# A change to a kernel

A Trainium2 kernel in raw Bass. Each change is traced through the code before it is run; then its result is given, and at the end why.

## The inputs

From the reference program:

~~~python
D_MODEL = 1024
BATCH = 1
SEQ = 1024
DEPTH = 1
POOL_WINDOWS = (2, 4, 8, 16)
N_POOL_GROUPS = len(POOL_WINDOWS)
POOL_WIDTH = D_MODEL
POOL_GROUP = POOL_WIDTH // N_POOL_GROUPS
HEAD_DIM = 64
N_Q_HEADS = D_MODEL // HEAD_DIM
N_KV_HEADS = 2
GQA_GROUP = N_Q_HEADS // N_KV_HEADS
WINDOW = 128
BLOCK = 128
ROPE_DIM = HEAD_DIM // 4
ROPE_THETA = 500000.0
Q_WIDTH = N_Q_HEADS * HEAD_DIM
KV_WIDTH = N_KV_HEADS * HEAD_DIM
D_FF = 2816
CONV_WIDTH = 3
EPS = 1e-6
IN_WIDTH = POOL_WIDTH + Q_WIDTH + 2 * KV_WIDTH + 2 * D_MODEL
DEPTH_2 = 2
CTX_LEN = 256
GRID_W = 64
Q_BLOCK = 128
ROPE_THETA_2 = 10000.0
NORM_EPS = 1e-6
N_MIXERS = 2
GQA_HEADS = 16
GQA_KV_HEADS = 4
GQA_GROUP_2 = GQA_HEADS // GQA_KV_HEADS
GQA_HEAD_DIM = 64
GQA_WIDTH = GQA_HEADS * GQA_HEAD_DIM
GQA_KV_WIDTH = GQA_KV_HEADS * GQA_HEAD_DIM
GQA_IN_COLS = 2 * GQA_KV_WIDTH + 2 * GQA_WIDTH
GQA_CTX_COLS = 2 * GQA_KV_WIDTH
MLA_HEADS = 16
MLA_NOPE = 64
MLA_ROPE = 32
MLA_V = 64
MLA_Q_LORA = 384
def setup_inputs(seed=0):
    out = dict(first_inputs(seed))
    for name, value in second_inputs(seed + 1).items():
        if name != "x":
            out[name + "_2"] = value
    return out
def setup_inputs(seed=0):
    import zlib
    import numpy as np
    out = dict(_drawn_inputs(seed))
    spreads = {}
    factors = {'b_gate': 2.956,
     'q_norm': 8.0,
     'k_norm': 8.0,
     'sinks': 8.0,
     'conv_b': 4.179,
     'ctx_2': 8.0,
     'c_ctx_2': 4.734,
     'l0_b_mod_2': 8.0,
     'l0_norm_2': 8.0,
     'l0_q_norm_2': 8.0,
     'l0_k_norm_2': 8.0,
     'l1_b_mod_2': 8.0,
     'l1_norm_2': 8.0,
     'l1_kv_a_norm_2': 8.0,
     'l1_q_a_norm_2': 8.0,
     'l1_w_q_b_2': 5.495,
     'l1_q_norm_2': 8.0,
     'l1_k_nope_norm_2': 8.0,
     'l1_k_rope_norm_2': 8.0}
    for name, (base, spread) in spreads.items():
        noise = np.random.default_rng([zlib.crc32(name.encode()), seed]).standard_normal(out[name].shape)
        drawn = base * np.exp(spread * noise) if base else spread * noise
        out[name] = __import__('jax').numpy.asarray(drawn.astype(out[name].dtype))
    for name, factor in factors.items():
        out[name] = (out[name] * factor).astype(out[name].dtype)
    return out
~~~

## The kernel

This version passes the check below. Parts that the changes do not touch are left out, as marked.

~~~python
from contextlib import ExitStack
import numpy as np
import concourse.bass as bass
from concourse import mybir
F32 = mybir.dt.float32
R32 = mybir.dt.float32r
I32 = mybir.dt.int32
ALU = mybir.AluOpType
ACT = mybir.ActivationFunctionType
AX = mybir.AxisListType
P = 128
D = 1024
KT = D // P
S = 1024
CTX = 256
N = S + CTX
C = 512
# ... lines 18 to 22 left out
PAD = 16
MASKED = -1e30
LN_EXP = "natural_log_exp_and_others"
CHUNKS_X = [(0, C), (C, C)]
CHUNKS_ALL = [(0, C), (C, C), (S, CTX)]
# ... lines 28 to 59 left out
        self.name, self.array, self.first, self.panels, self.cols, upp = spec
# ... lines 61 to 70 left out
STREAM = {s.name: s for s in STREAMS}
for _i, _s in enumerate(STREAMS):
    _s.next = STREAMS[_i + 1] if _i + 1 < len(STREAMS) else None
# ... lines 74 to 76 left out
def mixed_program(nc, A, out):
    ctx = ExitStack()
    with ctx:
        def sem(name):
            return ctx.enter_context(nc.semaphore(name))
        def dram(name, shape):
            return nc.dram_tensor(name, shape, F32, kind="Internal").ap()
        class Scope:
            def __init__(self):
                self.stack = ExitStack()
            def sb(self, name, shape, dt=F32, side="left"):
                return self.stack.enter_context(nc.sbuf_tensor(name, shape, dt, side=side))
# ... lines 89 to 95 left out
        ident = base.sb("ident", [P, P], R32)
# ... lines 97 to 103 left out
        PBX = ctx.enter_context(nc.psum_tensor("PBX", [P, 3 * C], F32))
        PB = [PBX[:, b * C:b * C + C] for b in range(3)]
        PMX = ctx.enter_context(nc.psum_tensor("PMX", [P, 3 * C], F32))
        PD = [ctx.enter_context(nc.psum_tensor(f"PD{b}", [P, C], F32)) for b in range(2)]
# ... lines 108 to 126 left out
        def end_phase(eng, name, wait=True):
# ... lines 128 to 131 left out
        def wait_phase(eng, k, on_pe=True):
# ... lines 133 to 135 left out
        def pairs(eng, count, body, peel=False):
# ... lines 137 to 160 left out
        def split_hi(act, st, s, pair, used, idx, cols=None):
# ... lines 162 to 165 left out
            act.activation(w_hi[s][:, 0:cols], w_stage[s][:, 0:cols], ACT.Copy).then_inc(w_hi_done, 1)
# ... lines 167 to 182 left out
        def split_stream(pool, st, norm=None, beside=None, without_last=False):
# ... lines 184 to 387 left out
        norm_sems = [sem(f"norm_{x}") for x in ("squares", "sum", "rsqrt", "scaled", "hi", "lo")]
        norms_before = [0, 0]
        class Norm:
            def __init__(self, name, scope, chunks, gain, shift, HH, HL, src, first=0, kt=KT, dim=D, ring=4):
# ... lines 392 to 397 left out
                self.sq, self.acc, self.rs, self.t, self.hi, self.lo = norm_sems
# ... lines 399 to 401 left out
            def act(self, act, loaded=None):
# ... lines 403 to 415 left out
                for ci, (o, n) in enumerate(self.chunks):
                    ahead = list(range(kt)) if ci + 1 < len(self.chunks) else []
# ... lines 418 to 423 left out
                    act.activation(r, SIDE[ci % 2][:, 0:n], ACT.Ln, bias=EPS, scale=1.0 / self.dim).then_inc(self.rs, 1)
                    act.wait_ge(self.rs, 2 * (self.c0 + ci) + 1)
                    act.activation(r, r, ACT.Exp, scale=-0.5).then_inc(self.rs, 1)
                    for k in range(kt):
                        j = ci * kt + k
                        act.wait_ge(self.t, self.j0 + j + 1)
                        act.activation(self.HH[:, k, o:o + n], self.T[j % 2][:, 0:n], ACT.Identity,
                                       bias=self.shift(k, ci)).then_inc(self.hi, 1)
                        if ahead and k % 2 == 0:
                            square(ci + 1, ahead.pop(0))
            def pe(self, pe):
                for ci, (o, n) in enumerate(self.chunks):
                    if ci >= 2:
                        pe.wait_ge(self.rs, 2 * (self.c0 + ci) - 2)
                    elif ci == 0 and self.c0:
                        pe.wait_ge(self.rs, 2 * self.c0)
                    for k in range(self.kt):
                        j = ci * self.kt + k
                        pe.wait_ge(self.sq, self.j0 + j + 1)
                        pe.matmul(SIDE[ci % 2][:, 0:n], ones[:, :].bitcast(F32), self.SQ[j % self.RING][:, 0:n],
                                  start=(k == 0), stop=(k == self.kt - 1)).then_inc(self.acc, 1)
            def ready(self, pe):
                return lambda c, k: pe.wait_ge(self.lo, self.j0 + c * self.kt + k + 1)
            def dve(self, dve):
                for ci, (o, n) in enumerate(self.chunks):
                    dve.wait_ge(self.rs, 2 * (self.c0 + ci) + 2)
                    def low(k):
                        j = ci * self.kt + k
                        dve.wait_ge(self.hi, self.j0 + j + 1)
# ... lines 453 to 467 left out
        ahead_sems = [sem(f"ahead_{x}") for x in ("squares", "added", "sums", "rsqrt", "scaled", "hi", "lo")]
        ahead_before = [0, 0, 1]
        class NormAhead:
            def __init__(self, st, chunks, gain, shift, T, pool_adds=None):
# ... lines 472 to 475 left out
                self.sq, self.acc, self.sum, self.rs, self.t, self.hi, self.lo = ahead_sems
# ... lines 477 to 501 left out
            def begin(self, eng):
                if self.a0 == 1:
                    eng.sem_inc(self.acc, 1)
                eng.wait_ge(units_done, self.st.u0)
                eng.memset(ACC[:, :], 0.0).then_inc(self.acc, 1)
# ... lines 507 to 519 left out
            def act_rsqrt(self, act, c):
# ... lines 521 to 523 left out
                act.activation(r, SIDE[c % 2][:, 0:n], ACT.Ln, bias=EPS, scale=1.0 / D).then_inc(self.rs, 1)
                act.wait_ge(self.rs, 2 * (self.c0 + c) + 1)
                act.activation(r, r, ACT.Exp, scale=-0.5).then_inc(self.rs, 1)
            def act(self, act):
                for c, (o, n) in enumerate(self.chunks):
                    for k in range(KT):
                        j = self.j0 + c * KT + k
                        act.wait_ge(self.t, j + 1)
                        act.activation(self.HH[:, k, o:o + n], self.T[k % 2][:, 0:n], ACT.Identity,
                                       bias=self.shift(k, c)).then_inc(self.hi, 1)
# ... lines 534 to 546 left out
            def dve(self, dve, begun=0):
                for c, (o, n) in enumerate(self.chunks):
                    def low(k):
                        j = self.j0 + c * KT + k
                        dve.wait_ge(self.hi, j + 1)
# ... lines 552 to 561 left out
        class NormBeside(NormAhead):
            def pool_ctx(self, pool, i):
                for t in range(2):
                    pool.wait_ge(self.sq, i * 2 + (self.j0 + t + 1))
                    pool.wait_ge(self.acc, i * 2 + (self.a0 + t + 1))
                    pool.tensor_tensor(ACC[:, S:N], ACC[:, S:N], SQ[t][:, 0:CTX], ALU.add).then_inc(self.acc, 1)
# ... lines 568 to 640 left out
        UP, SA, SB = [pool_scope.sb(f"pool_{x}", [P, PAD + S]) for x in ("u", "sa", "sb")]
# ... lines 642 to 669 left out
        def pool_act(act):
            st, sp_ = STREAM["u"], STREAM["pool"]
            def mixed(u):
                act.wait_ge(units_done, sp_.u0 + u + 1)
                tile = u // 2
                act.activation(MIX[:, tile, (u % 2) * C:(u % 2) * C + C], BANK[u % 4], ACT.Copy,
                               scale=vec("pool_scale", tile)).then_inc(unit_evac, 1)
            for j in range(8):
                if j:
                    act.wait_ge(pool_res, j)
                for c in range(2):
                    u = 2 * j + c
                    act.wait_ge(units_done, st.u0 + u + 1)
                    act.activation(UP[:, PAD + c * C:PAD + c * C + C], BANK[u % 4], ACT.Copy).then_inc(unit_evac, 1)
# ... lines 684 to 693 left out
        def pool_dve(dve):
# ... lines 695 to 699 left out
            for j in range(8):
                g = j // 2
                dve.wait_ge(unit_evac, EVAC_CREDIT + STREAM["u"].u0 + 2 * j + 2)
                src, dst, other, lo = UP, SA, SB, 0
                for d in range(g + 1):
# ... lines 705 to 710 left out
                    src, dst, other = dst, other, dst
# ... lines 712 to 731 left out
        class Heads:
# ... lines 733 to 741 left out
            def act_raw(self, act, j, b, ps, n):
# ... lines 743 to 745 left out
                act.activation(self.b.ZG[b][0:r, 0:n], ps, ACT.Copy, scale=self.gain).then_inc(self.evacuated, 1)
# ... lines 747 to 765 left out
            def act_scale(self, act, j, b, n):
                act.wait_ge(self.mean, j + (self.j0 + 1))
                r = self.b.RS[b][0:self.rows, 0:n]
                act.activation(r, SIDE[b][0:self.rows, 0:n], ACT.Ln, bias=EPS, scale=1.0 / self.dim).then_inc(self.rs, 1)
                act.wait_ge(self.rs, j * 2 + (2 * self.j0 + 1))
                act.activation(r, r, ACT.Exp, scale=-0.5).then_inc(self.rs, 1)
# ... lines 772 to 827 left out
        def lagged(eng, st, U, begin, finish, finish_first=False, after=None):
# ... lines 829 to 878 left out
        def heads_sp(sp, hd, st, chunks, stores, per_panel=1):
            units = body_units(st, chunks, per_panel)
            U = len(units)
            def body(i, last):
                load_next(sp, st, i, last)
                for u, (s, m, c, o, n) in enumerate(units):
                    rows, hi, lo = stores(i, s, m, o, n)
# ... lines 886 to 890 left out
        class Values:
            def __init__(self, name, scope, width):
# ... lines 893 to 895 left out
                self.hi, self.stored = sem(f"{name}_hi"), [sem(f"{name}_stored{b}") for b in range(2)]
            def units(self, tiles, panels):
                return [(s, t) for s in range(panels) for t in range(tiles)]
            def pe(self, pe, st, first, panels, tiles, u_first, HH, HL, kt, banks):
                for j, (s, t) in enumerate(self.units(tiles, panels)):
                    slot = (first + s) % 2
                    if t == 0:
                        pe.wait_ge(w_split, SPLIT_CREDIT + st.p0 + first + s + 1)
                    unit_begin(pe, st.u0 + u_first + j, banks)
                    ps = BANK[(u_first + j) % banks][:, 0:self.width]
                    for k in range(kt):
                        w = slice(k * self.width, (k + 1) * self.width)
                        tok = slice(t * P, (t + 1) * P)
                        mm = split3(pe, ps, HH[:, k, tok], HL[:, k, tok], w_hi[slot][:, w], w_lo[slot][:, w],
                                    k == 0, k == kt - 1)
                    mm.then_inc(units_done, 1)
            def act(self, act, st, panels, tiles, u_first, banks):
                for j, _ in enumerate(self.units(tiles, panels)):
# ... lines 914 to 916 left out
                    act.activation(self.VH[j % 2][:, :], BANK[(u_first + j) % banks][:, 0:self.width], ACT.Copy).then_inc(self.hi, 1)
            def dve(self, dve, st, panels, tiles, u_first, banks):
                for j, _ in enumerate(self.units(tiles, panels)):
                    dve.wait_ge(self.hi, j + 1)
# ... lines 921 to 1016 left out
        B = P
# ... lines 1018 to 1051 left out
        X = x_scope.sb("X", [P, KT, N], side="right")
# ... lines 1053 to 1078 left out
        def swa_sp(sp):
# ... lines 1080 to 1082 left out
            def load_kv(g):
                if g:
                    sp.wait_ge(a1["scores"], HALF)
                    sp.wait_ge(a1["pv"], HALF)
                r = slice(64 * g, 64 * g + 64)
                for dst, src in ((swa_K1[0:64, :], kh_d[r, 0:S]), (swa_K1[64:128, :], kl_d[r, 0:S]),
# ... lines 1089 to 1091 left out
                    sp.dma_start(dst.bitcast(F32), src).then_inc(a1["kv"], 16)
# ... lines 1093 to 1131 left out
        def swa_pe(pe):
# ... lines 1133 to 1159 left out
            def bcast(K):
                pe.wait_ge(a1["diag"], K + 1)
                if K:
                    pe.wait_ge(a1["row"], K)
                pe.matmul(swa_BC, ones[:, :], swa_D[K % 2][:, :, :], start=True, stop=True).then_inc(a1["bcast"], 1)
            def scores(K):
# ... lines 1166 to 1168 left out
                pe.wait_ge(a1["row"], K + (2 if t < 7 else 1))
                if K >= 2:
                    pe.wait_ge(a1["exp"], K - 1)
# ... lines 1172 to 1175 left out
                pe.matmul(s, ident[:, :], swa_MT[:, :, 0:m], start=False, stop=True).then_inc(a1["scores"], 1)
            def values(K):
# ... lines 1178 to 1183 left out
                for x, (kt_, b, at) in enumerate(parts):
                    ph, pl = swa_PH[b % 4][:, :, at:at + B], swa_PL[b % 4][:, :, at:at + B]
# ... lines 1186 to 1188 left out
                mm.then_inc(a1["pv"], 1)
# ... lines 1190 to 1226 left out
        def swa_act(act):
            act.preload_act_table_set(LN_EXP)
            sc = 64 ** -0.5
            def gate(m):
                p, attn, c = gate_kind(m)
                z = swa_Z[m % 2][:, :]
                dst = swa_G[p % 2][:, c * C:c * C + C] if attn else z
                act.wait_ge(unit_evac, EVAC_CREDIT + GATES.u0 + m + 1)
                act.activation(z, z, ACT.Exp, scale=-1.0).then_inc(a1["gate_link"], 1)
# ... lines 1236 to 1240 left out
                act.activation(dst, z, ACT.Exp, scale=-1.0).then_inc(a1["gate"], 1)
            def row(K):
                p, t = K // 8, K % 8
                q = p % 2
                act.wait_ge(a1["bcast"], K + 1)
                if t == 0:
                    act.wait_ge(a1_q[q], 96 * (p // 2 + 1))
                if K >= 8:
                    act.wait_ge(a1["den"], K // 2 - 3)
                bc = swa_BC.rearrange("p (h s) -> p h s", h=2)
                act.activation(swa_Q2[q][64:65, :, t * B:(t + 1) * B], bc[64:65], ACT.Copy).then_inc(a1["link"], 1)
                es = swa_ES[(K // 2) % 4][64:128, K % 2]
                for h in range(2):
                    at = VEC_AT["sinks"] + 2 * p + h
                    act.activation(es[:, h, :], bc[64:128, h, :], ACT.Exp, scale=sc, bias=VEC[64:128, at:at + 1])\
                       .then_inc(a1["row"] if h else a1["link"], 1)
            def probs(K):
# ... lines 1258 to 1262 left out
                act.activation(swa_PF[K % 2][:, :, 0:m], s, ACT.Exp, scale=sc).then_inc(a1["exp"], 1)
                if K >= 3:
                    act.wait_ge(a1["pv"], K - 2)
                act.wait_ge(a1["exp"], K + 1)
                act.activation(swa_PH[K % 4][:, :, 0:m], swa_PF[K % 2][:, :, 0:m], ACT.Copy).then_inc(a1["hi"], 1)
            def rden(f):
# ... lines 1269 to 1273 left out
                act.activation(swa_RD[f][0:64], swa_RD[f][0:64], ACT.Exp, scale=-1.0).then_inc(a1["rden"], 1)
            def act_tail():
# ... lines 1276 to 1279 left out
                act.wait_ge(a1["pv"], STEPS)
# ... lines 1281 to 1310 left out
        def swa_pool(pool):
# ... lines 1312 to 1325 left out
            for K in range(STEPS):
# ... lines 1327 to 1330 left out
                pool.wait_ge(a1["hi"], K + 1)
# ... lines 1332 to 1340 left out
        def swa_dve(dve):
# ... lines 1342 to 1367 left out
            def maxima(K):
# ... lines 1369 to 1377 left out
                if K >= 2:
                    dve.wait_ge(a1["bcast"], K - 1)
                dve.tensor_tensor(swa_D[K % 2][:, :, :], ident_f[:, :].unsqueeze(1).to_broadcast([P, 2, B]),
                                  swa_M[K % 2][:, :].unsqueeze(2).to_broadcast([P, 2, B]), ALU.mult).then_inc(a1["diag"], 1)
            def den(f):
                dve.wait_ge(a1["pv"], 2 * f + 2)
                dve.wait_ge(a1["row"], 2 * f + 2)
# ... lines 1385 to 1468 left out
        class MixSplit:
            def __init__(self, name, scope, src, n, first):
                self.src, self.n, self.first = src, n, len(first)
                rest = range(self.first, KT)
                self.H = [h for h, _ in first] + [scope.sb(f"{name}_hi{k}", [P, n], R32)[:, :] for k in rest]
                self.L = [l for _, l in first] + [scope.sb(f"{name}_lo{k}", [P, n], R32)[:, :] for k in rest]
                self.hi, self.lo = sem(f"{name}_hi_done"), sem(f"{name}_lo_done")
            def high(self, act, k):
                act.activation(self.H[k][:, 0:self.n], self.src[:, k, 0:self.n], ACT.Copy).then_inc(self.hi, 1)
            def low(self, dve, k):
                dve.wait_ge(self.hi, k + 1)
# ... lines 1480 to 1495 left out
            def pe(self, pe, st, chunks, banks, sums=None, tail=None, late=None):
                project(pe, st, chunks, Tiles(self.H), Tiles(self.L), banks, ready=lambda c, k: pe.wait_ge(self.lo, k + 1),
                        first="k_outermost", sums=sums, tail=tail, late=late)
# ... lines 1499 to 1516 left out
        MODS_IN = len(FFN_GROUPS) - 1
# ... lines 1518 to 1541 left out
        def out_dve(dve):
# ... lines 1543 to 1545 left out
            add_residual(dve, STREAM["out"], CHUNKS_X, 4, beside=mods_beside(dve, 0),
                         ahead=lambda: norm2.dve_scaled(dve, 0, 0))
# ... lines 1548 to 1559 left out
        def ffn_act(act):
            act.wait_ge(conv_pad, 2)
            for g, (f0, nf) in enumerate(FFN_GROUPS):
                st = STREAM[f"up{g}"]
                act.wait_ge(unit_evac, EVAC_CREDIT + st.u0)
                with act.Fori(0, nf) as i:
                    for u in range(4):
# ... lines 1567 to 1570 left out
                        act.activation(CU[s][:, 2 + c * C:2 + c * C + C], BANK[u], ACT.Copy).then_inc(unit_evac, 1)
# ... lines 1572 to 1577 left out
        def ffn_dve(dve):
# ... lines 1579 to 1582 left out
            for g, (f0, nf) in enumerate(FFN_GROUPS):
# ... lines 1584 to 1608 left out
                add_residual(dve, STREAM[f"down{g}"], CHUNKS_X, 4, beside=mods_beside(dve, 4 * g + 4) if g < MODS_IN else None,
                             norm=l0norm if g == MODS_IN else None)
            next_lo(dve, STREAM["down3"], 0, True, 1)
        gate_stored = [sem(f"gate_stored{u}") for u in range(6)]
        class SiluGates:
            def __init__(self, name, scope, st, chunks, banks):
# ... lines 1615 to 1617 left out
                self.G = [scope.sb(f"{name}{u}", [P, C]) for u in range(self.U)]
                self.stored = gate_stored
            def pe(self, pe, HH, HL, norm=None):
                pe.wait_ge(unit_evac, EVAC_CREDIT + self.st.u0)
                if norm is None:
                    project(pe, self.st, self.chunks, HH, HL, self.banks)
                else:
                    project(pe, self.st, self.chunks, HH, HL, self.banks, ready=norm.ready(pe), first="together",
                            sums=lambda c: norm.pe_sum(pe, c))
# ... lines 1627 to 1636 left out
            def sp(self, sp):
# ... lines 1638 to 1642 left out
                        sp.wait_ge(unit_evac, i * self.U + (EVAC_CREDIT + self.st.u0 + u + 1))
                        sp.dma_start(gate_d[bass.ds(i * 2 + (self.st.first + s), 1), :, o:o + n].rearrange("o p n -> (o p) n"),
                                     self.G[u][:, 0:n]).then_inc(self.stored[u], 16)
# ... lines 1646 to 1652 stand in the diff
                    [scope.sb(f"{name}_v{a}{q}", [P, N // P, P], R32, side) for a in range(2)])
# ... lines 1654 to 1669 stand in the diff
                self.load_inc = 16 * (4 if self.mla else 6)
                self.const_n = 32 + 3 + (32 if self.mla else 0)
                self.v_and_const = [sem(f"{name}_v_and_const{q}") for q in range(2)]
                self.RD = scope.sb(f"{name}_rd", [64, C])
                self.T = scope.sb(f"{name}_t", [P, C])
                self.loaded = [sem(f"{name}_loaded{q}") for q in range(2)]
                self.gate_loaded = sem(f"{name}_gate_loaded")
                (self.max, self.red, self.bcast, self.row_done, self.scores, self.exp, self.hi,
# ... lines 1678 to 1691 stand in the diff
                    self.ahead = [(0, t) for t in range(4)]
                else:
                    plan = [(2 * t - 2, "max", (0, 1), t) for t in range(1, 4)] + [(6, "max", (0, 2), 0)]
                    plan += [(8, "bcast", (0, 1), 0), (11, "bcast", (0, 2), 0)]
                    plan += [(10 + 2 * t, "max", (1, 0), t) for t in range(4)]
                    plan += [(18, "max", (1, 1), 0), (20, "bcast", (1, 0), 0)]
                    self.ahead = [(0, t) for t in range(4)] + [(1, 0)]
                self.plan = plan
                tiles = [p[2] for p in plan if p[1] == "max"]
                self.NT = len(tiles)
                self.last_tile = {group: n for n, group in enumerate(tiles)}
# ... lines 1703 to 1709 stand in the diff
                q, kk = divmod(k, self.SB // 2)
                res, n_tile = [], 0
                for step, kind, (dh, c), t in self.plan:
                    if step == kk and not (last and q == 1 and dh):
                        n = n_tile if kind == "max" else self.last_tile[dh, c]
                        res.append((kind, (q + dh) % 2, c, t, (q + dh) * self.NC + c,
                                    len(self.ahead) + q * self.NT + n, dh + q == 2))
# ... lines 1717 to 1722 stand in the diff
                for k in range(lag):
                    step(0, k, False)
                    if begun is not None:
                        begun(k)
                def body(i, last):
                    for k in range(lag, self.SB + lag):
                        if k < self.SB or not last:
                            step(i + k // self.SB, k % self.SB, last)
                        elif k == self.SB and behind is not None:
                            behind()
                        finish(i, k)
                        if begun is not None and self.mla and isinstance(i, int) and i == 0:
                            begun(k)
                pairs(eng, HEADS // 2, body, peel=begun is not None and self.mla)
            def ended(self, finish, i, k, lags):
                for c, lag in enumerate(lags[:self.NC]):
                    x = k - lag
                    if x < self.SB and self.steps[x][4] and self.steps[x][1] == c:
                        finish(i, x)
            def wait_lo(self, eng, i, k):
                b = 0 if k < 0 else 1
                k %= self.SB
                mine = self.dve_lo(k)
                count = sum(1 for x in range(k + 1) if self.dve_lo(x) == mine)
                n = self.n_dve if mine else self.n_pool
                eng.wait_ge(self.lo_dve if mine else self.lo_pool, i * n + (b * n + count))
# ... lines 1749 to 1782 left out
            def sp(self, sp, beside=None):
# ... lines 1784 to 1787 left out
                def body(i, last):
                    sp.wait_ge(self.scores, i * self.SB + CR_SC)
                    self.load_k(sp, 1, kv_row(i, 1))
                    self.load_q(sp, 1, i * 2 + 1)
                    sp.wait_ge(self.pv, i * self.SB + CR_PV2)
                    self.load_q_lo(sp, 1, i * 2 + 1)
                    self.load_v(sp, 1, kv_row(i, 1))
                    sp.wait_ge(self.fin, i * (2 * self.NC) + CR_FIN2)
                    sp.dma_start(self.G[:, :], gate_d[bass.ds(i, 1), :, 0:self.nq].rearrange("o p n -> (o p) n"))\
                      .then_inc(self.gate_loaded, 16)
                    if not last:
                        sp.wait_ge(self.scores, i * self.SB + (CR_SC + self.SB // 2))
                        self.load_k(sp, 0, kv_row(i + 1, 0))
                        self.load_q(sp, 0, i * 2 + 2)
                        sp.wait_ge(self.pv, i * self.SB + (CR_PV2 + self.SB // 2))
# ... lines 1803 to 1807 left out
            def pe_begin(self, pe):
                pe.sem_inc(self.pv, CR_PV2)
                pe.sem_inc(self.scores, CR_SC)
                pe.sem_inc(self.bcast, CR_B)
                SB, NC = self.SB, self.NC
                mr = self.dim if self.mla else P
                def maxima(i, q, c, t, tile, first_of_head, head):
# ... lines 1815 to 1818 left out
                    pe.wait_ge(self.red, i * (2 * self.NT) + (tile + CR_R))
                    kt = self.keys[c]
                    lo_, hi_ = kt[0] * P, (kt[-1] + 1) * P
                    for x, tt in enumerate(self.tiles_of(c, t)):
                        o = self.chunks[c][0] + tt * P
                        to = PMX[:, x * (hi_ - lo_):(x + 1) * (hi_ - lo_)]
                        for s in range(lo_, hi_, C):
                            e = min(s + C, hi_)
# ... lines 1827 to 1847 stand in the diff
                        pe.matmul(s, K[0][0:100, keys], Q[0][0:100, o:o + n], start=True, stop=False)
                        pe.matmul(s, K[0][0:96, keys], Q[1][0:96, o:o + n], start=False, stop=False)
                        mm = pe.matmul(s, K[1][0:96, keys], Q[0][0:96, o:o + n], start=False, stop=True)
# ... lines 1851 to 1854 left out
                def values(i, k):
                    q, c, t, first, last_ = self.steps[k]
                    n = self.chunks[c][1]
                    self.wait_lo(pe, i, k)
                    if first and c == 0:
# ... lines 1860 to 1867 stand in the diff
                def ahead(x):
                    maxima(0, 0, *self.ahead[x], x, x == 0, 0)
                def step(i, k, last):
                    for kind, q, c, t, g, tile, over in self.tasks(k, last):
                        if kind == "max":
                            maxima(i, q, c, t, tile, c == 0 and t == 0, i + 1 if over else i)
                        else:
                            bcast(i, c, g, tile)
                    scores(i, k)
                def rest(bank_free):
                    def first_steps(i, k, last):
                        if isinstance(i, int) and i == 0 and k < 2:
# ... lines 1880 to 1886 stand in the diff
            def act_begin(self, act):
                act.sem_inc(self.exp, CR_E)
                SB, NC = self.SB, self.NC
# ... lines 1890 to 1902 stand in the diff
                    x = q * NC + c
                    act.wait_ge(self.pv, i * SB + (k + CR_PV2 + 1))
                    act.wait_ge(self.norm, i * (2 * NC) + (x + CR_N))
                    act.activation(self.RD[:, 0:n], self.O[c][64:128, 0:n], ACT.Ln).then_inc(self.rden, 1)
                    act.wait_ge(self.rden, i * (4 * NC) + (2 * x + 1))
                    act.activation(self.RD[:, 0:n], self.RD[:, 0:n], ACT.Exp, scale=-1.0).then_inc(self.rden, 1)
                def step(i, k, last, between):
                    probs(i, k, between)
                lags, lag = (self.LAG + 1, self.LAG + 1, self.LAG + 2), self.LAG + (1 if self.mla else 2)
                def rest(split):
# ... lines 1913 to 1915 left out
                    def body(i, last):
                        for k in range(lag, SB + lag):
                            def reciprocal():
                                self.ended(rden, i, k, lags)
                            if k < SB or not last:
                                step(i + k // SB, k % SB, last, reciprocal)
                            else:
                                if k == SB:
                                    split.act_early(act)
                                reciprocal()
                    pairs(act, HEADS // 2, body)
# ... lines 1927 to 1934 stand in the diff
                def body(i, last):
                    for k in range(self.SB):
                        if not self.dve_lo(k):
                            self.low(pool, i, k)
                pairs(pool, HEADS // 2, body)
            def dve_begin(self, dve):
                SB, NC, R = self.SB, self.NC, 2 * self.NT
                dve.sem_inc(self.lo_dve, self.n_dve)
                dve.sem_inc(self.red, CR_R)
                dve.sem_inc(self.row_done, CR_ROW2)
                dve.sem_inc(self.norm, CR_N)
                dve.sem_inc(self.fin, CR_FIN2)
                def maxima(i, c, t, g, tile):
                    w, n = len(self.keys[c]) * P, len(self.tiles_of(c, t))
                    dve.wait_ge(self.max, i * R + (tile + 1))
# ... lines 1950 to 1961 stand in the diff
                    q, c = self.steps[k][:2]
                    o, n = self.chunks[c]
                    x = q * NC + c
                    h = slice(64 * q, 64 * q + 64)
                    dve.wait_ge(self.rden, i * (4 * NC) + (2 * x + 2))
                    dve.wait_ge(self.fin, i * (2 * NC) + (x + CR_FIN2))
                    dve.tensor_tensor(self.T[h, 0:n], self.O[c][0:64, 0:n], self.RD[:, 0:n], ALU.mult)\
                       .then_inc(self.norm, 1)
                    dve.wait_ge(self.norm, i * (2 * NC) + (x + CR_N + 1))
# ... lines 1971 to 1973 left out
                def ahead(x):
                    c, t = self.ahead[x]
                    maxima(0, c, t, c, x)
                def step(i, k, last):
                    for kind, q, c, t, g, tile, over in self.tasks(k, last):
                        if kind == "max":
                            maxima(i, c, t, g, tile)
                        else:
                            row(i, q, c, g)
                    if k and self.dve_lo(k - 1):
                        self.low(dve, i, k - 1)
# ... lines 1985 to 1991 stand in the diff
        lay0 = Scope()
        LH = lay0.sb("l0_hi", [P, KT, N], R32)
# ... lines 1994 to 1997 left out
        gates0 = SiluGates("l0_gate1", tmp, STREAM["l0_g1"], CHUNKS_ALL, 6)
# ... lines 1999 to 2008 left out
        gates1 = SiluGates("l0_gate2", tmp, STREAM["l0_g2"], CHUNKS_ALL, 6)
# ... lines 2010 to 2014 left out
        def l0q_sp(sp):
            heads_sp(sp, heads_q0, STREAM["l0_q"], CHUNKS_ALL,
# ... lines 2017 to 2034 left out
        NT = N // P
# ... lines 2036 to 2062 left out
        gqa = Attention("gqa", tmp, CHUNKS_ALL, (range(NT), range(NT), range(S // P, NT)), 64 ** -0.5, "gqa", MIX0, gqa_first, gqa_first_maxima)
        tmp.close()
        tmp = Scope()
        split_l0 = MixSplit("mix_l0", tmp, MIX0, N, gqa.free_tiles())
# ... lines 2067 to 2083 left out
        def l0out_dve(dve):
# ... lines 2085 to 2091 left out
            add_residual(dve, STREAM["l0_out"], CHUNKS_ALL, 3, gate=l0_gate, beside=beside,
                         ahead=lambda: l1norm.dve_scaled(dve, 0, 0))
# ... lines 2094 to 2142 left out
        QAH, QAL = [lora.sb(f"qa_{x}", [P, 3, S], R32) for x in ("hi", "lo")]
# ... lines 2144 to 2267 left out
        def l1a_act(act):
            st = STREAM["l1_a"]
            def evac(u):
# ... lines 2271 to 2274 left out
                act.activation(to, BANK[u % 6][:, 0:n], ACT.Copy).then_inc(unit_evac, 1)
# ... lines 2276 to 2347 left out
        def knv_act(act):
            act.preload_act_table_set(LN_EXP)
            def value(j):
# ... lines 2351 to 2353 left out
                act.activation(VH[j % V_RING][:, :], BANK[3 + j % 3], ACT.Copy).then_inc(v_hi, 1)
# ... lines 2355 to 2358 left out
            def scale(j):
# ... lines 2360 to 2364 left out
            for c, (o, n) in enumerate(CHUNKS_ALL):
                act.wait_ge(kr_sum, c + 1)
                act.activation(KRZ[:, o:o + n], KR_SUM[c][:, 0:n], ACT.Ln, bias=EPS, scale=1.0 / P).then_inc(kr_rs, 1)
            for c, (o, n) in enumerate(CHUNKS_ALL):
                act.wait_ge(kr_rs, c + 1)
                act.activation(KRZ[:, o:o + n], KRZ[:, o:o + n], ACT.Exp, scale=-0.5).then_inc(kr_rs, 1)
# ... lines 2371 to 2616 left out
        mla = Attention("mla", tmp, CHUNKS_X, (range(NT), range(NT)), 96 ** -0.5, "mla", MIX1, mla_first, mla_first_maxima)
# ... lines 2618 to 2784 left out
        def l0_sums(pe, c):
            if c == 0:
                keep_clock(pe, SIDE[1], 11)
            l1norm.pe_sum(pe, c)
        @block.tensor
        def _(pe):
# ... lines 2791 to 2815 left out
            gqa_ahead, gqa_bcast, gqa_rest = gqa.pe_begin(pe)
            l0g_pe(pe, gqa_ahead, gqa_bcast)
            end_phase(pe, "pe", wait=False)
# ... lines 2819 to 2826 stand in the diff
            end_phase(pe, "pe", wait=False)
            knv_pe(pe)
            end_phase(pe, "pe", wait=False)
            mla_ahead, mla_bcast, mla_rest = mla.pe_begin(pe)
# ... lines 2831 to 2834 left out
            keep_clock(pe, mla.FREE, 5)
            split_l1.pe(pe, STREAM["l1_out"], CHUNKS_X, 4)
        @block.gpsimd
        def _(pool):
# ... lines 2839 to 2852 left out
            gqa.pool(pool)
            st = STREAM["l0_out"]
            pool.wait_ge(split_l0.lo, 6)
# ... lines 2856 to 2872 left out
def _axial(rot):
    axis = rot // 2
    inv = np.power(np.float32(10000.0), -np.arange(0, axis, 2, dtype=np.float32) / np.float32(axis)).astype(np.float32)
    row = np.repeat(np.arange(S // 64, dtype=np.float32), 64)
# ... lines 2877 to 2978 left out
~~~

## The check

Each version is built for the chip and then run in the instruction-level simulator with its race detector on. The run must end, and the outputs must be finite and agree with the reference within bounds. A version can fail by a data race, a semaphore race, a deadlock, NaN or inf, wrong values, a read of memory that it has not written, or a refusal by the build. The simulator fills memory that was never written with NaN and refuses most reads of bytes that still belong to an earlier tile.

## Change 1, to the kernel above

~~~diff
--- before.py
+++ after.py
@@ -1646,7 +1646,7 @@
                 pairs(sp, self.st.panels // 2, body)
                 for u in range(self.U):
                     sp.wait_ge(self.stored[u], self.before + 16 * (self.st.panels // 2 + 1))
-        CR_PV2, CR_SC, CR_B, CR_E, CR_ROW2, CR_R, CR_N, CR_FIN2 = 4, 1, 2, 2, 1, 1, 4, 1
+        CR_PV2, CR_SC, CR_B, CR_E, CR_ROW2, CR_R, CR_N, CR_FIN2 = 6, 1, 2, 3, 1, 1, 4, 1
         def head_buffers(name, scope, q, layout, nq, side="left"):
             return ([scope.sb(f"{name}_k{a}{q}", [P, N], R32, side) for a in range(2)],
                     [scope.sb(f"{name}_q{a}{q}", [P, nq], R32, side) for a in range(2)],
@@ -1654,16 +1654,17 @@
         def first_maxima_buffers(name, scope, side="left"):
             return [scope.sb(f"{name}_m{b}", [P, 32], R32, side) for b in range(2)]
         class Attention:
-            LAG = 3
+            LAG = 4
             def __init__(self, name, scope, chunks, keys, scale, layout, mix, first, first_maxima):
                 self.name, self.chunks, self.keys, self.scale, self.mix = name, chunks, keys, scale, mix
                 self.mla = layout == "mla"
                 self.row = 96 if self.mla else 64
                 self.K, self.Q, self.V = zip(first, head_buffers(name, scope, 1, layout, chunks[-1][0] + chunks[-1][1]))
                 self.G = scope.sb(f"{name}_gate", [P, chunks[-1][0] + chunks[-1][1]])
-                self.PF = [scope.sb(f"{name}_pf{b}", [P, C]) for b in range(4)]
-                self.PH = [scope.sb(f"{name}_ph{b}", [P, C], R32) for b in range(4)]
-                self.PL = [scope.sb(f"{name}_pl{b}", [P, C], R32) for b in range(4)]
+                buffers = 5 if self.mla else 6
+                self.PF = [scope.sb(f"{name}_pf{b}", [P, C]) for b in range(buffers)]
+                self.PH = [scope.sb(f"{name}_ph{b}", [P, C], R32) for b in range(buffers)]
+                self.PL = [scope.sb(f"{name}_pl{b}", [P, C], R32) for b in range(buffers)]
                 self.M = first_maxima
                 self.dim = 96 if self.mla else 64
                 self.nq = chunks[-1][0] + chunks[-1][1]
@@ -1678,14 +1679,15 @@
                  self.lo_pool, self.lo_dve, self.pv, self.rden, self.norm, self.fin) = [sem(f"{name}_{x}") for x in (
                      "max", "red", "bcast", "row", "scores", "exp", "hi", "lo_pool", "lo_dve", "pv",
                      "rden", "norm", "fin")]
-                self.S = [PB[0], PB[1]]
-                self.BC = PB[2]
-                self.FREE = self.BC if self.mla else PMX[:, 0:C]
-                self.O = [PD[0], PD[1], self.BC]
+                self.S = PB
+                self.FREE = PB[2] if self.mla else PMX[:, 0:C]
+                self.O = [PD[0], PD[1], PMX[:, 3 * C - CTX:3 * C]]
                 self.steps = [(q, c, t, x == 0, x == len(keys[c]) - 1) for q in range(2) for c in range(len(chunks))
                               for x, t in enumerate(keys[c])]
                 self.SB = len(self.steps)
                 self.NC = len(chunks)
+                self.s_of, self.s_back = self.ring([3] * 6 + ([2] if self.mla else [2, 2]), CR_E)
+                self.p_of, self.p_back = self.ring([5] * 4 if self.mla else [6, 6, 5, 5], CR_PV2)
                 if self.mla:
                     plan = [(2 * t, "max", (0, 1), t) for t in range(4)] + [(8, "bcast", (0, 1), 0)]
                     plan += [(10 + 2 * t, "max", (1, 0), t) for t in range(4)] + [(18, "bcast", (1, 0), 0)]
@@ -1703,7 +1705,7 @@
                 self.fin_all = HEADS * self.NC + CR_FIN2
                 self.norm_all = HEADS * self.NC + CR_N
                 self.dve_lo = lambda k: k % (self.SB // 2) in ((3, 8, 13, 18) if self.mla else (7, 9, 13, 19))
-                self.lags = (self.LAG + 4, self.LAG + 4, 0) if self.mla else (self.LAG + 5, self.LAG + 2, self.LAG + 3)
+                self.lags = (self.LAG + 4, self.LAG + 3, 0) if self.mla else (self.LAG + 5, self.LAG + 2, self.LAG + 3)
                 self.n_dve = sum(1 for k in range(self.SB) if self.dve_lo(k))
                 self.n_pool = self.SB - self.n_dve
             def tasks(self, k, last):
@@ -1717,6 +1719,12 @@
                     if kind == "max":
                         n_tile += 1
                 return res
+            def ring(self, turns, most):
+                of = [b for n in turns * 2 for b in range(n)]
+                back = [next(d for d in range(1, self.SB) if of[k - d] == of[k]) for k in range(self.SB)]
+                return of, [min(d, most) for d in back]
+            def spread(self, c, first):
+                return PB[2] if first else self.O[min(c, 1)]
             def tiles_of(self, c, t):
                 return (0, 1) if c == 2 else (t,)
             def run(self, eng, step, finish, lag, behind=None, begun=None):
@@ -1827,21 +1835,21 @@
                             mm = pe.matmul(to[:, s - lo_:e - lo_], self.Q[q][0][0:mr, o:o + P], self.K[q][0][0:mr, s:e],
                                            start=True, stop=True)
                     mm.then_inc(self.max, 1)
-                def bcast(i, c, g, tile):
+                def bcast(i, c, g, tile, first=False):
                     n = self.chunks[c][1]
                     pe.wait_ge(self.red, i * (2 * self.NT) + (tile + CR_R + 1))
                     pe.wait_ge(self.row_done, i * (2 * NC) + (g + CR_ROW2))
-                    if NC == 3:
-                        pe.wait_ge(self.norm, i * (2 * NC) + ((g - 1) // NC * NC + CR_N))
-                    pe.matmul(self.BC[0:4, 0:n], self.M[g % 2][:, 0:4], ident[:, :].unsqueeze(1).to_broadcast([P, n // P, P]),
+                    if not first:
+                        pe.wait_ge(self.norm, i * (2 * NC) + (g - c // 2 - NC + CR_N + 1))
+                    pe.matmul(self.spread(c, first)[0:4, 0:n], self.M[g % 2][:, 0:4], ident[:, :].unsqueeze(1).to_broadcast([P, n // P, P]),
                               start=True, stop=True).then_inc(self.bcast, 1)
                 def scores(i, k):
                     q, c, t, first, _ = self.steps[k]
                     o, n = self.chunks[c]
                     if first:
                         pe.wait_ge(self.row_done, i * (2 * NC) + (q * NC + c + CR_ROW2 + 1))
-                    pe.wait_ge(self.exp, i * SB + (k - 2 + CR_E + 1))
-                    s = self.S[k % 2][:, 0:n]
+                    pe.wait_ge(self.exp, i * SB + (k - self.s_back[k] + CR_E + 1))
+                    s = self.S[self.s_of[k]][:, 0:n]
                     keys = slice(t * P, (t + 1) * P)
                     K, Q = self.K[q], self.Q[q]
                     if self.mla:
@@ -1860,8 +1868,10 @@
                         pe.wait_ge(self.v_and_const[q], i * 32 + self.const_n)
                     if first:
                         pe.wait_ge(self.norm, i * (2 * NC) + (q * NC + c - NC + CR_N + 1))
+                    if first and c == 1 and NC == 3:
+                        pe.wait_ge(self.row_done, i * (2 * NC) + (q * NC + 2 + CR_ROW2 + 1))
                     o = self.O[c][:, 0:n]
-                    ph, pl = self.PH[k % 4][:, 0:n], self.PL[k % 4][:, 0:n]
+                    ph, pl = self.PH[self.p_of[k]][:, 0:n], self.PL[self.p_of[k]][:, 0:n]
                     pe.matmul(o, self.V[q][0][:, t, :], ph, start=first, stop=False)
                     pe.matmul(o, self.V[q][1][:, t, :], ph, start=False, stop=False)
                     pe.matmul(o, self.V[q][0][:, t, :], pl, start=False, stop=last_).then_inc(self.pv, 1)
@@ -1880,7 +1890,7 @@
                             bank_free(k)
                         step(i, k, last)
                     self.run(pe, first_steps, lambda i, k: values(i, k - self.LAG), self.LAG)
-                return ahead, lambda: bcast(0, 0, 0, 3), rest
+                return ahead, lambda: bcast(0, 0, 0, 3, True), rest
             def free_tiles(self):
                 flat = [v.rearrange("p t d -> p (t d)") for v in self.V[0]]
                 return [flat, [k[:, :] for k in self.K[0]], [q[:, :] for q in self.Q[0]]]
@@ -1890,13 +1900,14 @@
                 def probs(i, k, between):
                     n = self.chunks[self.steps[k][1]][1]
                     act.wait_ge(self.scores, i * SB + (k + CR_SC + 1))
-                    self.wait_lo(act, i, k - 4)
-                    act.activation(self.PF[k % 4][:, 0:n], self.S[k % 2][:, 0:n], ACT.Exp, scale=self.scale)\
+                    self.wait_lo(act, i, k - self.p_back[k])
+                    act.activation(self.PF[self.p_of[k]][:, 0:n], self.S[self.s_of[k]][:, 0:n], ACT.Exp, scale=self.scale)\
                        .then_inc(self.exp, 1)
                     between()
-                    act.wait_ge(self.pv, i * SB + (k - 4 + CR_PV2 + 1))
+                    act.wait_ge(self.pv, i * SB + (k - self.p_back[k] + CR_PV2 + 1))
                     act.wait_ge(self.exp, i * SB + (k + CR_E + 1))
-                    act.activation(self.PH[k % 4][:, 0:n], self.PF[k % 4][:, 0:n], ACT.Copy).then_inc(self.hi, 1)
+                    b = self.p_of[k]
+                    act.activation(self.PH[b][:, 0:n], self.PF[b][:, 0:n], ACT.Copy).then_inc(self.hi, 1)
                 def rden(i, k):
                     q, c = self.steps[k][:2]
                     n = self.chunks[c][1]
@@ -1927,8 +1938,9 @@
                 return rest
             def low(self, eng, i, k):
                 n = self.chunks[self.steps[k][1]][1]
+                b = self.p_of[k]
                 eng.wait_ge(self.hi, i * self.SB + (k + 1))
-                eng.tensor_tensor(self.PL[k % 4][:, 0:n], self.PF[k % 4][:, 0:n], self.PH[k % 4][:, 0:n].bitcast(F32),
+                eng.tensor_tensor(self.PL[b][:, 0:n], self.PF[b][:, 0:n], self.PH[b][:, 0:n].bitcast(F32),
                                   ALU.subtract).then_inc(self.lo_dve if self.dve_lo(k) else self.lo_pool, 1)
             def pool(self, pool):
                 pool.sem_inc(self.lo_pool, self.n_pool)
@@ -1950,12 +1962,12 @@
                     dve.wait_ge(self.bcast, i * (2 * NC) + (g - 2 + CR_B + 1))
                     dve.tensor_reduce(self.M[g % 2][:, t:t + n], PMX[:, 0:n * w].rearrange("p (n w) -> p n w", n=n), AX.X,
                                       ALU.max, negate=True).then_inc(self.red, 1)
-                def row(i, q, c, g):
+                def row(i, q, c, g, first=False):
                     o, n = self.chunks[c]
                     r, m = self.row, n // P
                     dst = self.Q[q][0 if self.mla else 1][r:r + 4, o:o + n].rearrange("r (m p) -> r m p", m=m)
                     dve.wait_ge(self.bcast, i * (2 * NC) + (g + CR_B + 1))
-                    dve.tensor_tensor(dst, self.BC[0:4, 0:n].rearrange("r (m p) -> r m p", m=m),
+                    dve.tensor_tensor(dst, self.spread(c, first)[0:4, 0:n].rearrange("r (m p) -> r m p", m=m),
                                       ident_f[0:4, 0:m].unsqueeze(2).to_broadcast([4, m, P]), ALU.mult)\
                        .then_inc(self.row_done, 1)
                 def final(i, k):
@@ -1985,7 +1997,7 @@
                 def rest(split, begun):
                     self.run(dve, step, lambda i, k: self.ended(final, i, k, self.lags), max(self.lags),
                              lambda: split.dve_early(dve), begun)
-                return ahead, lambda: row(0, 0, 0, 0), rest
+                return ahead, lambda: row(0, 0, 0, 0, True), rest
         early0 = Scope()
         gqa_first = head_buffers("gqa", early0, 0, "gqa", N)
         gqa_first_maxima = first_maxima_buffers("gqa", early0)
@@ -2819,8 +2831,7 @@
             gqa_rest(lambda k: None)
             end_phase(pe, "pe", wait=False)
             keep_clock(pe, gqa.FREE, 5)
-            split_l0.pe(pe, STREAM["l0_out"], CHUNKS_ALL, 3, lambda c: l0_sums(pe, c), (4, 5),
-                        lambda: pe.wait_ge(gqa.norm, gqa.norm_all))
+            split_l0.pe(pe, STREAM["l0_out"], CHUNKS_ALL, 3, lambda c: l0_sums(pe, c), (4, 5))
             end_phase(pe, "pe", wait=False)
             keep_clock(pe, SIDE[1], 11)
             l1a_pe(pe)
~~~

### Trace

1. Diff, in order.
- Credits: `CR_PV2` 4→6, `CR_E` 2→3; `LAG` 3→4.
- PF/PH/PL: 4→6 buffers (gqa) or 5 (mla).
- `self.S` becomes PB[0..2]; `BC` goes. `O[2]` becomes PMX columns 1280:1536.
- Rings `s_of/s_back`, `p_of/p_back`; mla's second DVE lag stays at 7.
- `spread`: broadcasts go to PD0 (c=0) or PD1 (c=1,2), the first to PB[2].
- `bcast` has a new norm wait; `values` a new `row_done` wait.
- `probs`, `low` and `row` are reindexed; the `late` norm wait of `split_l0.pe` goes.

2. Shapes. gqa keys 10+10+2 give 22 steps a head, SB=44. mla gives 20, SB=40. `[3]*6+[2,2]` sums to 22 and `[3]*6+[2]` to 20; `[6,6,5,5]` is 22 and `[5]*4` is 20. Doubled, each ring covers SB.

3. Score ring. gqa k=0: `of[-1]=1`, `of[-2]=0`, back 2; the wait is exp ≥ 0-2+3+1=2, credit 3. k=2: distance 7, capped at 3; wait 3, met. k=18: back 3, k=20: back 2. Exp rises once per step after credit 3, so step k' finished means k'+4, which is the value awaited. A cap awaits a later step than the last user, which is stricter.

4. Probability ring. gqa k=0: step -5 held buffer 0, back 5. k=5: last user of buffer 5 is step 11 of the previous head, distance 16, capped at 6. k=12: back 6; k=17: back 5. The pv wait at k=0 is 2 against credit 6; at k=5 it is 6. Does the cap on k=5 await the wrong low semaphore? Step 11 is a Pool step (DVE has 7, 9, 13, 19), and k-6 is step 21, also Pool. Counts on Pool's semaphore include step 11. mla back is always 5, exact.

5. Cycle? `probs(k)` waits pv of k-5; PE issues `values(k-5)` in trip k-1, before `scores(k)`. `wait_lo(19)` at ACT trip 24 is met by DVE's `low(k-1)` in step 20. No loop.

6. PB[2] holds the first broadcast. `scores(0,0)` waits row_done ≥ 2, so row 0 has read it; scores for k=2 follow on PE. At the end of mla, `keep_clock(pe, mla.FREE, 5)` writes PB[2] only after `values(39)`, whose `wait_lo` implies every exp.

7. Broadcast over O. gqa g=3, c=0, step 20: norm ≥ 3-3+5=5, which is final x=0, the last reader of PD0. DVE gives it in trip 9+9=18. g=4: norm ≥ 6, x=1. g=5, c=2: 5-1-3+5=6, also x=1, right for PD1. Can the c=2 broadcast overwrite c=1's before its row? It waits `row_done` ≥ g+1, row g-1 finished. Can it be overwritten by values? c=1 values begin in trip 14, the broadcast is in 11, and the new wait (2+1+1=4) demands row 2. mla g=2: norm ≥ 5, given in DVE trip 17, needed in 18; g=3: x=1, given in DVE trip 26, needed in trip 28.

8. Reciprocals. gqa ACT lags are 5, 5, 6 and DVE's 9, 6, 7: c=0 at 14/18, c=1 at 24/25, c=2 at 27/28. pv of 9, 19, 21 comes in PE trips 13, 23, 25. RD is rewritten at 27 after norm for c=1, given at 25. The waits point backwards, so no cycle.

9. `O[2]` in PMX bank 2. Maxima for c=0,1 write columns 0:1280, so their piece 1024:1280 lies in that bank, with `start=True`. The Trainium skill's PSUM page says such a write clears the written-bits of the whole bank in the quadrants. Does it split the group? Values 20 and 21 run in trips 24 and 25, next head's steps 2 and 3. The step 2 maximum comes before `scores(24)` and `values(20)`; step 3 has no task; the next maximum is at step 4. The group is whole, and clearing bits leaves its data. Steps 42 and 43 fall in the same places of the next pair.

10. Bytes there: the DVE reduce reads 0:1280, values write 1280:1536, disjoint; c=2 maxima use 0:512. Rewriting waits norm for x-3. Yet the reduce after step 2 reads bank 2 while `values(20)` may write it: `values` waits low, norm and row_done, none of which follows that reduce. The PSUM page calls two engines in one bank and quadrant at once a collision on the chip. No printed wait closes this; it is an exposure for B if the detector judges by bank instead of bytes.

11. Another pair: the step 4 maximum against the c=2 reads. ACT's reciprocal in trip 27 follows `scores(27)`, later than that maximum on PE. DVE's final in trip 28 may meet the maximum of step 10, trip 32, bytes disjoint again.

12. Removed `late` wait: it guarded PB[2] as the old `O[2]`. PB[2] now holds scores, consumed before the last values. Its banks may be PMX, but k=7 products wait `lo` ≥ 8, which needs the last heads' MIX. The bank table and `project` are left out.

13. Space: gqa grows by 2+2+2 buffers of 2 KiB, 12 KiB, mla by 6 KiB; the total cannot be formed. Operands stay legal: DVE and ACT read PSUM, each with one PSUM tensor input.

14. Weighing. Credits, rings and accumulation order are consistent, and every reuse of the same bytes has a wait. The riskiest access is `O[2]` beside the maxima in PMX bank 2: trip order keeps its group whole and its columns are disjoint, while the bank-level overlap stays open. The forecast is a pass, with a bank conflict as the main alternative.

Verdict before the run: it passes the check (chance of passing: 60 in 100).

### Result

The version failed with a data race.

~~~text
PsumBankConflict: PSUM bank conflict (core 0): DVE READ(PMX) and the earlier PE WRITE(PMX) both use PSUM bank 5, partitions 0-31, and nothing orders them: the earlier instruction is PE instruction #8097 and engine DVE is only synchronized with PE instructions through #8087.
Prior Instruction I-18938 :  PE Matmult out=[dt.float32@PMX_set+1280:[[1536, 128], [1, 256]]] in=[dt.float32r@gqa_pl4_set:[[512, 128], [1, 256]], dt.float32r@gqa_v00_set+1152:[[1280, 128], [1, 128]]] start_tensor_calc=False stop_tensor_calc=True tile_size=(128, 128) tile_position=(0, 0)  update:S[gqa_pv]++1
Current Instruction I-9698 : DVE TensorReduce wait:S[gqa_bcast]>=R[DVE_tmp_9631] out=[dt.float32r@gqa_m0_set+2:[[32, 128], [1, 1]]] in=[dt.float32@PMX_set:[[1536, 128], [1280, 1], [1, 1280]]] op=AluOpType.max axis=AxisListType.X negate=True  update:S[gqa_red]++1
~~~

## Trying a fix

Trace step 10 found this. `gqa_pl4` and `start_tensor_calc=False stop_tensor_calc=True` identify the write as `values(21)` into columns 1280:1536; `gqa_m0_set+2` is the step 2 reduce of 0:1280. DVE is synchronized only through #8087, before #8097. The repair must order that reduce and the later reads.

~~~diff
--- before.py
+++ after.py
@@ -1879,4 +1879,7 @@
                     maxima(0, 0, *self.ahead[x], x, x == 0, 0)
                 def step(i, k, last):
+                    head, kk = divmod(k, SB // 2)
+                    if NC == 3 and kk == 10:
+                        pe.wait_ge(self.norm, i * (2 * NC) + (head * NC + CR_N))
                     for kind, q, c, t, g, tile, over in self.tasks(k, last):
                         if kind == "max":
@@ -1885,4 +1888,6 @@
                             bcast(i, c, g, tile)
                     scores(i, k)
+                    if NC == 3 and kk in (2, 4):
+                        pe.wait_ge(self.red, i * (2 * self.NT) + (tile + CR_R + 1))
                 def rest(bank_free):
                     def first_steps(i, k, last):
@@ -2832,4 +2837,5 @@
             end_phase(pe, "pe", wait=False)
             keep_clock(pe, gqa.FREE, 5)
+            pe.wait_ge(gqa.norm, gqa.norm_all)
             split_l0.pe(pe, STREAM["l0_out"], CHUNKS_ALL, 3, lambda c: l0_sums(pe, c), (4, 5))
             end_phase(pe, "pe", wait=False)
~~~

The step 2 wait puts the reduce before values 20 and 21; the step 4 wait puts its reduce before the reciprocal's read; the norm wait puts the last c=2 read before the step 10 maximum. No wait is emitted for a task the last pair skips. DVE needs nothing later from PE, so no cycle appears. The waits add no space. The early `norm_all` wait rests on left-out split code, and another hidden fault remains the main risk. Chance of passing: 77 in 100.

The patched version passed the check.

The pass confirms that the message's conflict is gone. In attention the added waits on `red` and `norm` order both uses of the bank and keep `O[2]` and the three score banks, giving up PE's run-ahead past two reduces. The `norm_all` wait guesses at the left-out bank table and `project`; it holds back the whole projection, perhaps more than needed. The sentence that no wait is emitted for a task the last pair skips holds for the `red` waits only: the `norm` wait tests only `NC == 3 and kk == 10`, so it is also emitted in the second head of the last pair, where `tasks` drops the maximum. It is harmless there, since the final multiply that it awaits comes four trips earlier. No hunk was tested alone, and the patched version was not run on a chip.

## Why change 1 failed

The rule is in the Trainium skill's PSUM page: two engines must be ordered per bank and quadrant, even at disjoint columns. A chip would be harmed too: an unordered overlap raises `PSUM_COLLISION` and can spoil the read. Before the change `O[2]` was `PB[2]`, a bank that `maxima` never touches, so the `red` wait in PE's `maxima` and the `max` wait in DVE's were all the order that PMX needed there.

The trace in hindsight. Step 10 found the place: "No printed wait closes this". It then made the fault depend on whether "the detector judges by bank instead of bytes", and step 14 forecast a pass. The PSUM page's collision rule covers disjoint columns, so the overlap was a fault on the chip whatever the detector did, and the forecast should have counted it as a likely data race.

Step 11 repeated the error with "bytes disjoint again" for the final multiply in trip 28 against the maximum of trip 32; no printed wait of the failing version was found to order them (not run alone). It also missed ACT's reciprocal read of `O[2]` in trip 27 beside the DVE reduce of trip 26: its `norm` wait of 6 is met in trip 25, and two readers of one bank collide as well (likely, not run alone). The patched version leaves `O[2]` in PMX and orders these pairs too: a `norm` wait before the step 10 maximum, and a `red` wait at step 4 ahead of the scores that ACT's read follows.

Step 12 let the `late` wait go because PB[2] was free, yet noted that the projection's banks "may be PMX". The `lo` wait that it names guards only the k=7 products, while the order is `k_outermost`, so earlier products could start before the last read of `O[2]`; whether any of them reaches its bank depends on the bank table, which is left out.

Recounted, the credits, rings and trips of steps 2 to 9 hold.

To carry over. When a change moves an accumulator into unused columns of a PSUM bank that another engine reads, list every access by bank and quadrant and require a wait between engines. Disjoint columns close nothing.
